# A change to a kernel

A Trainium2 kernel in raw Bass. Each change is traced through the code before it is run; then its result is given, and at the end why.

## The inputs

From the reference program:

~~~python
D_MODEL = 1024
BATCH = 1
SEQ = 256
DEPTH = 2
D_FF = 2816
DN_HEADS = 4
DN_HEAD_DIM = 128
DN_KEY_DIM = DN_HEADS * DN_HEAD_DIM
DN_VAL_DIM = DN_HEADS * DN_HEAD_DIM
DN_CONV = 4
DN_CHUNK = 64
CV_CHANNELS = 512
CV_KERNEL = 31
MLA_HEADS = 4
MLA_Q_LORA = 384
MLA_KV_LORA = 256
MLA_NOPE = 128
MLA_ROPE = 64
MLA_V = 128
ATTN_BLOCK = 128
ROPE_THETA = 10000.0
N_BRANCHES = 3
DEEPNORM_ALPHA = (2 * DEPTH) ** 0.25
DEEPNORM_BETA = (8 * DEPTH) ** -0.25
NORM_EPS = 1e-5
IN_SIZES = (DN_KEY_DIM, DN_KEY_DIM, DN_VAL_DIM, DN_VAL_DIM, DN_HEADS, DN_HEADS,
            2 * CV_CHANNELS, MLA_Q_LORA, MLA_KV_LORA, MLA_ROPE, N_BRANCHES * D_MODEL)
D_IN = sum(IN_SIZES)
N_MIXERS = 2
CONV_WIDTH = 3
ATTN_GROUPS = ((128, 1), (512, 4), (2048, 16))
N_GROUPS = len(ATTN_GROUPS)
HEADS_PER_GROUP = 5
HEAD_DIM = 64
ATTN_WIDTH = N_GROUPS * HEADS_PER_GROUP * HEAD_DIM
N_EXPERTS = 8
TOP_K = 2
D_FF_EXPERT = 2816
RMS_EPS = 1e-6
N_EVEN = (DEPTH + 1) // 2
N_ODD = DEPTH // 2
def setup_inputs(seed=0):
    out = dict(first_inputs(seed))
    for name, value in second_inputs(seed + 1).items():
        if name != "x":
            out[name + "_2"] = value
    return out
def setup_inputs(seed=0):
    import zlib
    import numpy as np
    out = dict(_drawn_inputs(seed))
    spreads = {}
    factors = {'b_gate': 8.0,
     'dn_a_log': 2.888,
     'dn_norm_w': 18.223,
     'cv_glu_b': 7.794,
     'cv_dw_b': 6.033,
     'cv_ln_g': 8.0,
     'cv_ln_b': 8.0,
     'cv_b_pw2': 4.579,
     'mla_q_norm_w': 8.0,
     'mla_kv_norm_w': 8.0}
    for name, (base, spread) in spreads.items():
        noise = np.random.default_rng([zlib.crc32(name.encode()), seed]).standard_normal(out[name].shape)
        drawn = base * np.exp(spread * noise) if base else spread * noise
        out[name] = jnp.asarray(drawn.astype(out[name].dtype))
    for name, factor in factors.items():
        out[name] = (out[name] * factor).astype(out[name].dtype)
    return out
~~~

## The kernel

This version passes the check below. Parts that the changes do not touch are left out, as marked.

~~~python
from contextlib import ExitStack
import numpy as np
import concourse.bass as bass
from concourse import mybir
F32 = mybir.dt.float32
F32R = mybir.dt.float32r
I32 = mybir.dt.int32
ALU = mybir.AluOpType
ACT = mybir.ActivationFunctionType
AX = mybir.AxisListType
P = 128
SEQ, D, DEPTH = 256, 1024, 2
TT = SEQ // P
KD = D // P
FF, FSTEP = 2816, 256
NS = FF // FSTEP
FB = FSTEP // P
HEADS, HD, CHUNK = 4, 128, 64
CV, TAPS = 512, 31
CB = CV // P
QL, KVL, NOPE, ROPE, VD = 384, 256, 128, 64, 128
# ... lines 22 to 24 left out
LN_EPS, RMS_EPS, L2_EPS = 1e-5, 1e-6, 1e-6
# ... lines 26 to 40 left out
FFN_LAYER = 2 * NS
MIX_USES = 20
LN_LAYER = 3
ROW_GATE, ROW_CONV, ROW_GLU, ROW_DWB, ROW_LNG, ROW_LNB, ROW_PW, ROW_QN, ROW_KVN, ROWS = (
# ... lines 45 to 72 left out
COLUMN_USES, ROW_USES = (1, 2, 3, 4, 8, 9, 10, 11, 12, 13), (5, 6)
BRANCH_USES, OUT_USES = (14, 16, 17), (18, 19)
SPLIT_USES = sorted(COLUMN_USES + ROW_USES + BRANCH_USES + OUT_USES)
# ... lines 76 to 78 left out
OUT_PARTS = 10
SECOND_COLUMNS, SECOND_ROWS = (1, 2, 3, 4, 5), (9, 10, 11, 12, 13)
SECOND_SPLITS = SECOND_COLUMNS + SECOND_ROWS
# ... lines 82 to 107 left out
PANEL_WORDS = max(sum(-(-rows // P) * cols for _, rows, cols in [(m, r, c) for m, _, r, _, c in pieces])
# ... lines 109 to 116 left out
def build(nc, a, out):
    with ExitStack() as ctx:
# ... lines 119 to 122 left out
        def v3(tile, at, *dims):
            n = int(np.prod(dims))
            piece = tile[:, at:at + n]
            if len(dims) == 1:
                return piece
            names = "abcd"[:len(dims)]
            return piece.rearrange(f"p ({' '.join(names)}) -> p {' '.join(names)}", **dict(zip(names, dims)))
        weights_at = -(-nc.sbuf_base // 32) * 32
        gate_w = sb("gate_w", [P, KD, FSTEP])
        up_w = sb("up_w", [P, KD, FSTEP])
        down_w = sb("down_w", [P, FB, D])
# ... lines 134 to 147 left out
        pcol = sb("pcol", [P, ROWS])
# ... lines 149 to 173 left out
        panel_rest = [nc.alloc_sbuf_tensor_at(f"panel_rest{i}", [P, PANEL_WORDS], F32R, offset=panel_at[i]) for i in range(2)]
# ... lines 175 to 179 left out
        banks = ctx.enter_context(nc.psum_tensor("banks", [P, 8, 512], F32))
        acc = banks[:, 0:4, :].rearrange("p (t n) c -> p t (n c)", t=TT)
        act_t = v3(ffn_tmp, FB * SEQ, FB, SEQ)
        mod_w = v3(mod_unit, 0, KD, MOD_COLS)
        def parts(at, step, *dims):
            return [v3(ffn_arena, at + j * step, *dims) for j in range(2)]
# ... lines 186 to 191 stand in the diff
            return (cols // P, D) if name[0] == "d" else (KD, cols)
        def expert_tile(name, rest=False):
            dims = expert_shape(name)
            if name == "d5":
                return v3(mod_rest if rest else mod_sum, 1024, *dims)
# ... lines 197 to 207 left out
        inv_t = v3(arena, 7168, TT, HEADS, P)
        v_beta = v3(arena, 8192, TT, HEADS, HD)
# ... lines 210 to 222 left out
        k_dec = v3(arena, 15408, TT, HEADS, HD)
        oT_parts = [v3(ffn_arena, at, HEADS, SEQ) for at in (15408, 2048)]
        qk_sq = v3(arena, 16432, 4, HEADS, HD)
        u_tok = v3(arena, 16432, TT, HEADS, HD)
        wT = v3(arena, 17456, TT, HEADS, P)
        states = [v3(arena, 18480, HEADS, HD), v3(arena, 13360, HEADS, HD)]
# ... lines 229 to 234 left out
        cvT = v3(mod_unit, 1024, CB, SEQ)
        cv_parts = parts(2048, 1024, CB, SEQ)
# ... lines 237 to 243 left out
        q_rot = v3(arena, 9472, TT, HEADS, ROPE)
        qrT = v3(arena, 9984, 2, SEQ)
        k_rot = v3(arena, 10496, TT, 2, ROPE)
        krT = v3(arena, 10752, SEQ)
# ... lines 248 to 251 left out
        moT_parts = [v3(ffn_arena, at, HEADS, SEQ) for at in (15104, 6144)]
# ... lines 253 to 309 left out
        gate_in, up_in, down_in, mod_in = sem("gate_in"), sem("up_in"), sem("down_in"), sem("mod_in")
        gate_done, up_done, down_done = sem("gate_done"), sem("up_done"), sem("down_done")
        gate_high, up_high, down_high = sem("gate_high"), sem("up_high"), sem("down_high")
        gate_low, up_low, down_low = sem("gate_low"), sem("up_low"), sem("down_low")
# ... lines 314 to 335 left out
        join_done, uw_done, uw_copied = sem("join_done"), sem("uw_done"), sem("uw_copied")
        read_done, v_new_ready, o_done, o_copied = sem("read_done"), sem("v_new_ready"), sem("o_done"), sem("o_copied")
        write_done, state_ready = sem("write_done"), sem("state_ready")
        o_var, o_std, o_ready, o_turned = sem("o_var"), sem("o_std"), sem("o_ready"), sem("o_turned")
        out_high, out_low = sem("out_high"), sem("out_low")
# ... lines 341 to 343 left out
        y_done, y_merged = sem("y_done"), sem("y_merged")
        lora_var, lora_std, lora_norm, lora_turned, lora_ready = (
            sem("lora_var"), sem("lora_std"), sem("lora_norm"), sem("lora_turned"), sem("lora_ready"))
        up_pair, up_taken, qv_done, v_taken, q_rotated = sem("up_pair"), sem("up_taken"), sem("qv_done"), sem("v_taken"), sem("q_rotated")
        rot_turned, rot_ready = sem("rot_turned"), sem("rot_ready")
        score_done, max_ready, exp_ready, prob_ready = sem("score_done"), sem("max_ready"), sem("exp_ready"), sem("prob_ready")
        probT_done, probT_ready, mo_done = sem("probT_done"), sem("probT_ready"), sem("mo_done")
# ... lines 351 to 370 left out
        def expert_done(i, name, before=False):
            return i * E_LOADS + load_number(name) + 1 - (E_LOADS if before else 0)
        def expert_half(i, name, h, before=False):
# ... lines 374 to 616 left out
        def _(pool):
# ... lines 618 to 654 left out
            for l in range(DEPTH):
                pool.wait_ge(z_taken, l + 1)
# ... lines 657 to 667 stand in the diff
            for g in range(AG):
# ... lines 669 to 671 left out
        mm = nc.tensor.matmul
        def turn(out, tile):
            k = tile.shape[0]
            return nc.tensor.transpose(out, tile, ident[0:k, 0:k])
# ... lines 676 to 685 left out
        def ffn_gate(pe, n, s, ffn_in=ffn_in):
            pe.wait_ge(gate_low, n + s + 2)
            pe.wait_ge(silu_done, n + s + 1)
            ffn_in(4, gate_parts).then_inc(gate_done, 1)
# ... lines 690 to 693 left out
        def down_block(units, weights, f, t, start, stop):
            for c in range(2):
# ... lines 696 to 704 stand in the diff
                    for f in range(FB):
                        last = down_block(units, weights, f, t, False, s == NS - 1 and f == FB - 1)
                    if t == TT - 1:
                        last.then_inc(down_done, 1)
                    elif s == NS - 1:
                        last.then_inc(tile_done, 1)
        def ffn_down(pe, n, s, first=False, final=False, units=unit_parts, weights=down_parts, width=SEQ):
            pe.wait_ge(down_low, n + s + 2)
            pe.wait_ge(act_ready, n + s + 1)
            for f in range(FB):
# ... lines 715 to 721 stand in the diff
            ffn_gate(pe, n, 1)
            ffn_up(pe, n, 1)
            ffn_down(pe, n, 0, first=True)
            with pe.Fori(2, NS - 1) as s:
                ffn_gate(pe, n, s)
                ffn_up(pe, n, s)
# ... lines 728 to 734 stand in the diff
                for t in range(TT):
# ... lines 736 to 740 left out
        def expert_in_pe(pe, i, name, bank, skipped=0, first=False):
# ... lines 742 to 750 left out
        def expert_gate_pe(pe, i, s, step, first=False):
# ... lines 752 to 845 left out
        act_fn = nc.scalar.activation
        def panel_high(act, n, s, landed_, done, tile, weights, high):
            act.wait_ge(landed_, (n + s) * 16 + 16)
            act.wait_ge(done, n + s + 1)
            for half in halves(tile):
                act_fn(weights[0][:, half, :], tile[:, half, :], ACT.Copy).then_inc(high, 1)
# ... lines 852 to 872 left out
        def silu_act(act, n, s, width):
# ... lines 874 to 884 stand in the diff
                    down_act(act, n, s)
                act.wait_ge(unit_ready, n + s + 2)
                act_fn((last_unit_parts if final else unit_parts)[0], act_t, ACT.Copy).then_inc(unit_high, 1)
            up_act(act, n, 0)
            with act.Fori(0, NS - 1) as s:
                step(s)
            step(NS - 1, True)
        def expert_high_act(act, i, name, skipped=0, which=(0, 1)):
            loads, own = slot_loads(name)
            extra = 1 if E_SLOT[name] in (E_SLOT["g0"], E_SLOT["u0"]) else 0
            tile, high = expert_tile(name), expert_high(name)
            at = E_ORDER.index(name) - 3
            whole = E_ORDER[at] in E_NARROW and name not in E_NARROW
            for h in which:
# ... lines 899 to 902 left out
                act_fn(high[:, half, :], tile[:, half, :], ACT.Copy).then_inc(expert_hi, 1 if h else 1 + skipped)
        def expert_silu_act(act, i, s, step, width):
            act.wait_ge(expert_used, expert_half(i, f"g{s}", 1))
            act.wait_ge(unit_ready, step + 1)
            act_fn(ffn_tmp[:, 0:width], banks[:, 4, 0:width], ACT.Silu).then_inc(silu_done, 1)
# ... lines 908 to 912 left out
        def expert_act(act, i, weigh_act, gathered_act, slots_act, last=False):
# ... lines 914 to 944 left out
        def std_act(act, m, eps, tiles=range(TT)):
            for t in tiles:
                act.wait_ge(var_ready, m * TT - TT + t + 1)
                act_fn(spread[:, t, 0:1], moments[:, t, 1:2], ACT.Sqrt, bias=eps).then_inc(std_ready, 1)
# ... lines 949 to 965 left out
        def panel_low(dve, n, s, high, tile, weights, low):
            for i, half in enumerate(halves(tile)):
                dve.wait_ge(high, (n + s) * 2 + i + 1)
                last = tt(weights[1][:, half, :], tile[:, half, :], weights[0][:, half, :].bitcast(F32), ALU.subtract)
            last.then_inc(low, 1)
        def gate_vec(dve, n, s):
            panel_low(dve, n, s, gate_high, gate_w, gate_parts, gate_low)
# ... lines 973 to 976 left out
        def x_low_vec(dve, f, x=x_parts, width=SEQ):
            for i, half in enumerate(halves(HT)):
                dve.wait_ge(x_high, f * 2 + i + 1)
                tt(x[1][:, half, :], HT[:, half, 0:width], x[0][:, half, :].bitcast(F32), ALU.subtract).then_inc(x_low, 1)
        def turned_vec(dve, f):
            dve.wait_ge(x_high, f * 2 + 1)
            tt(x_parts[1][:, :, 0:P], turned_tile(0), x_parts[0][:, :, 0:P].bitcast(F32), ALU.subtract).then_inc(x_low, 1)
            dve.wait_ge(x_half, f + 1)
            tt(x_parts[1][:, 0:4, P:], turned_tile(1)[:, 0:4, :], x_parts[0][:, 0:4, P:].bitcast(F32), ALU.subtract)
            dve.wait_ge(x_high, f * 2 + 2)
            tt(x_parts[1][:, 4:8, P:], turned_tile(1)[:, 4:8, :], x_parts[0][:, 4:8, P:].bitcast(F32), ALU.subtract).then_inc(x_low, 1)
        def unit_vec(dve, n, s, width):
# ... lines 989 to 995 stand in the diff
                if m is not None and not final:
                    mod_vec(dve, m, s + 1, bass.ds(s * MOD_COLS + MOD_COLS, MOD_COLS))
                elif m is not None:
                    mod_vec(dve, m, NS, slice(NS * MOD_COLS, 3 * D))
# ... lines 1000 to 1006 stand in the diff
                    down_vec(dve, n, s)
                units = last_unit_parts if final else unit_parts
                dve.wait_ge(unit_high, n + s + 1)
                tt(units[1], act_t, units[0].bitcast(F32), ALU.subtract).then_inc(act_ready, 1)
            up_vec(dve, n, 0)
            if m is not None:
                mod_vec(dve, m, 0, slice(0, MOD_COLS))
            gate_vec(dve, n, 1)
            unit_vec(dve, n, 0, FB * SEQ)
            up_vec(dve, n, 1)
            if m is not None:
                mod_vec(dve, m, 1, slice(MOD_COLS, 2 * MOD_COLS))
            down_vec(dve, n, 0)
            dve.wait_ge(unit_high, n + 1)
            tt(unit_parts[1], act_t, unit_parts[0].bitcast(F32), ALU.subtract).then_inc(act_ready, 1)
            with dve.Fori(1, NS - 1) as s:
                step(s)
            step(NS - 1, True)
        def expert_low_vec(dve, i, name, skipped=0, which=(0, 1)):
            tile, rest, high = expert_tile(name), expert_tile(name, True), expert_high(name)
            for h in which:
                half = halves(tile)[h]
                dve.wait_ge(expert_hi, (E_AT + expert_done(i, name)) * 2 - 1 + h)
                tt(rest[:, half, :], tile[:, half, :], high[:, half, :].bitcast(F32), ALU.subtract).then_inc(expert_lo, 1 if h else 1 + skipped)
# ... lines 1031 to 1039 left out
        def expert_vec(dve, i, last=False):
# ... lines 1041 to 1096 left out
        def mixer_pe(pe, l):
# ... lines 1098 to 1104 left out
            def half_ready(q):
                pe.wait_ge(half_low, l * MIX_HALVES + q + 1)
                return mix_half(q)[:0:-1]
# ... lines 1108 to 1249 left out
            for t in range(TT):
                for b in range(CB):
                    last = turn(banks[:, 4 + t, b * P:(b + 1) * P], cv_acc[:, b, t * P:(t + 1) * P])
            last.then_inc(cv_turned, 1)
# ... lines 1254 to 1260 stand in the diff
            last.then_inc(uw_done, 1)
# ... lines 1262 to 1266 left out
            def out_half(bank, use, src, j, half):
                weights = half_ready(2 * SPLIT_USES.index(use) + j // 2)
                b = 2 * (j % 2) + half
                for k in range(4):
                    last = split_mm(banks[:, bank + j, half * SEQ:(half + 1) * SEQ], [w[:, k, b * P:(b + 1) * P] for w in weights],
                                    [v[:, k, :] for v in src], k == 0, k == 3)
                return last
# ... lines 1274 to 1293 stand in the diff
                src = v_new if c else u_tok
                if c < 3:
                    for h in range(HEADS):
                        last = mm(banks[:, 2, h * HD:(h + 1) * HD], k_dec[r, t, h, :], src[r, t, h, :], start=True, stop=True)
                    last.then_inc(write_done, 1)
                if c == 1:
                    pe.wait_ge(o_copied, l * 4 + c)
                for h in range(HEADS):
                    if c:
# ... lines 1303 to 1309 stand in the diff
                bank = (0, 0, 1, 2, 2)[b]
                at = (0, SEQ, 0, 0, SEQ)[b]
                for t in range(TT):
                    last = turn(banks[:, bank, at + t * P:at + (t + 1) * P], lora[:, t, b * P:(b + 1) * P])
# ... lines 1314 to 1331 left out
            for j in range(4):
                pe.wait_ge(y_merged, l * 12 + j + 1)
                src, w, kb = (cqT, uq_h, QB) if j < 2 else (ckvT, ukv_h, KVB)
                for half in range(2):
                    h = 2 * (j % 2) + half
                    for k in range(kb):
# ... lines 1338 to 1357 stand in the diff
                if t == 0:
                    return banks[:, 4 + 3 * (h % 2), (h // 2) * P:(h // 2 + 1) * P]
                return banks[:, 5 + h % 2, (h // 2) * SEQ:(h // 2 + 1) * SEQ]
            for two in range(2):
# ... lines 1362 to 1369 left out
            pe.wait_ge(out_low, l * OUT_PARTS + 4)
# ... lines 1371 to 1374 left out
            for h in range(HEADS):
                for i in range(3):
                    src = first_s[:, h, :] if i == 0 else second_s[:, h, (i - 1) * P:i * P]
                    last = turn(banks[:, 4 + (h * 3 + i) // 4, ((h * 3 + i) % 4) * P:((h * 3 + i) % 4 + 1) * P], src)
            last.then_inc(probT_done, 1)
# ... lines 1380 to 1392 stand in the diff
                    for k in range(4):
                        if t == 0 and k % 2 == 0:
                            half_ready(2 * SPLIT_USES.index(18 + i) + k // 2)
                            pe.wait_ge(out_low, l * OUT_PARTS + 6 + (4 * i + k) // 2 + 1)
                        weights = mix_half(2 * SPLIT_USES.index(18 + i) + k // 2)[:0:-1]
# ... lines 1398 to 1402 left out
        def param_act(act, l):
# ... lines 1404 to 1406 left out
            act_fn(dwcol[:, 0:TAPS * CB], banks[:, 5, P:P + TAPS * CB], ACT.Copy).then_inc(param_ready, 1)
        def mixer_act(act, l):
            def copy(out, src):
                return act_fn(out, src, ACT.Copy)
            def flat(ap):
                return ap.rearrange("p a b -> p (a b)")
            def high(q):
# ... lines 1414 to 1416 left out
                else:
                    act.wait_ge(panel_in_second[use % 2], l * SECOND_LAYER[use % 2] + 16 * (sum(u % 2 == use % 2 for u in SPLIT_USES[:q // 2]) + 1))
                if 11 <= q < 15:
                    act.wait_ge(half_used, l * 4 + q - 10)
                elif 27 <= q < 30:
                    act.wait_ge(y_done, l * 12 + 2 * (q - 26))
# ... lines 1423 to 1429 stand in the diff
                copy(dst, raw_).then_inc(half_high, 1)
            def gate_pair(i):
                act.wait_ge(pair_done, l * 22 + (i if i < 19 else 22))
                for half in range(2):
                    b = 2 * (i - 11) + half
                    dst = HT[:, b - KD, :] if KD <= b < 2 * KD else gates[:, b, :]
                    last = act_fn(dst, banks[:, 4 + i % 4, half * SEQ:(half + 1) * SEQ], ACT.Sigmoid,
                                  bias=pcol[:, ROW_GATE + b:ROW_GATE + b + 1])
                last.then_inc(pair_taken, 1)
            act.drain()
            copy(x_parts[0], HT[:]).then_inc(half_high, 1)
# ... lines 1441 to 1445 left out
            for i in range(6):
                act.wait_ge(pair_done, l * 22 + i + 1)
                copy(raw[:, 2 * i:2 * i + 2, 4:260], banks[:, 4 + i % 4, :].rearrange("p (a b) -> p a b", a=2)).then_inc(pair_taken, 1)
# ... lines 1449 to 1451 left out
            for i in range(6, 10):
                act.wait_ge(pair_done, l * 22 + i + 1)
                for half in range(2):
                    b = 2 * (i - 6) + half
                    dst = glu_a[:, b, :] if b < CB else glu_s[:, b - CB, :]
                    last = act_fn(dst, banks[:, 4 + i % 4, half * SEQ:(half + 1) * SEQ], ACT.Identity if b < CB else ACT.Sigmoid,
                                  bias=pcol[:, ROW_GLU + b:ROW_GLU + b + 1])
# ... lines 1459 to 1530 left out
            for i in range(5):
                for t in range(TT):
# ... lines 1533 to 1535 left out
                    copy(turn_b[:, t, :, :].rearrange("p h c -> p (h c)"), banks[:, t, :]).then_inc(turn_copied, 1)
# ... lines 1537 to 1541 left out
                    gate_pair(18 + i)
            act.wait_ge(lora_var, l + 1)
# ... lines 1544 to 1566 stand in the diff
                dst = cqT[:, b, :] if b < QB else ckvT[:, b - QB, :]
                last = act_fn(dst, banks[:, bank, at:at + SEQ], ACT.Identity, scale=pcol[:, ROW_QN + b:ROW_QN + b + 1], bias=0.0)
            last.then_inc(lora_ready, 1)
            act.wait_ge(o_var, l + 1)
            act_fn(o_scale, o_sum, ACT.Sqrt, scale=1.0 / HD, bias=LN_EPS).then_inc(o_std, 1)
# ... lines 1572 to 1574 left out
            for t in range(TT):
                last = copy(v_tok[:, t, :], banks[:, t, :])
            last.then_inc(v_taken, 1)
            for j in range(4):
# ... lines 1579 to 1590 stand in the diff
                for i, tile in enumerate((first_s, second_s)):
                    c = 4 * i + h
                    last = act_fn(tile[:, h, :], tile[:, h, :], ACT.Exp, scale=MLA_SCALE, bias=s_max[:, c:c + 1], accum_out=s_sum[:, c:c + 1])
            act.drain().then_inc(exp_ready, 1)
            high(29)
            act.wait_ge(probT_done, l + 1)
# ... lines 1597 to 1605 stand in the diff
                act.wait_ge(y_merged, l * 12 + 8 + j + 1)
                copy(merged_parts[0][:, 2 * j:2 * j + 2, :], merged[:, 2 * j:2 * j + 2, :]).then_inc(out_high, 1)
            high(32)
            high(33)
        def mixer_vec(dve, l):
# ... lines 1611 to 1614 left out
            def low(first, last):
                for q in range(first, last):
                    raw_, rest, high = mix_half(q)
                    dve.wait_ge(half_high, l * MIX_SPLITS + q + 2)
                    tt(rest, raw_, high.bitcast(F32), ALU.subtract).then_inc(half_low, 1)
            dve.wait_ge(half_high, l * MIX_SPLITS + 1)
            tt(x_parts[1], HT[:], x_parts[0].bitcast(F32), ALU.subtract).then_inc(mix_low, 1)
# ... lines 1622 to 1663 left out
            def taps(first, last):
                for j in range(first, last):
                    dve.drain()
                    for b in range(CB):
                        w = dwcol[:, CB * j + b:CB * j + b + 1]
                        src = glu_pad[:, b, 2 + j:2 + j + SEQ]
                        if j == 0:
                            ts(cv_acc[:, b, :], src, w, pcol[:, ROW_DWB + b:ROW_DWB + b + 1], ALU.mult, ALU.add)
                        else:
                            stt(cv_acc[:, b, :], src, w, cv_acc[:, b, :], ALU.mult, ALU.add)
# ... lines 1674 to 1682 stand in the diff
            dve.drain()
# ... lines 1684 to 1753 left out
            tt(inv8, one(ident[:]).to_broadcast([P, TT * HEADS, P]), inv8, ALU.subtract).then_inc(inv_start, 1)
# ... lines 1755 to 1770 left out
            for i in range(5):
# ... lines 1772 to 1774 left out
                for t in range(TT):
                    dve.wait_ge(join_done, l * 10 + 2 * i + t + 1)
                    if i < 4:
                        f = inv[:, t, :, :].rearrange("p h c -> p (h c)")
# ... lines 1779 to 1788 stand in the diff
            dve.wait_ge(cv_turned, l + 1)
# ... lines 1790 to 1807 left out
            low(24, 25)
# ... lines 1809 to 1814 stand in the diff
                    b = 2 * j + half
                    last = stt(merged[:, b, :], banks[:, 4 + j, half * SEQ:(half + 1) * SEQ], pcol[:, ROW_PW + b:ROW_PW + b + 1],
                               HT[:, b, :], ALU.add, ALU.mult)
                last.then_inc(y_merged, 1)
            for c in range(4):
                t, r = c // 2, slice((c % 2) * CHUNK, (c % 2 + 1) * CHUNK)
                if c:
# ... lines 1822 to 1827 stand in the diff
                        nc.vector.tensor_copy(states[0].rearrange("p h c -> p (h c)"), banks[:, 2, :]).then_inc(state_ready, 1)
                    else:
                        for h in range(HEADS):
                            last = stt(states[c % 2][:, h, :], states[(c + 1) % 2][:, h, :], chunk_e[:, 4 * c + h:4 * c + h + 1], banks[:, 2, h * HD:(h + 1) * HD],
# ... lines 1832 to 1845 stand in the diff
            sq8 = square.rearrange("p t (h c) -> p (t h) c", h=HEADS)
# ... lines 1847 to 1859 left out
            def merge(j, first_y, first_gate, bank):
                dve.wait_ge(y_done, l * 12 + first_y + j + 1)
# ... lines 1862 to 1864 left out
                tt(m, m, branch, ALU.add).then_inc(y_merged, 1)
# ... lines 1866 to 1884 left out
            dve.drain().then_inc(q_rotated, 1)
            low(27, 28)
            for i in range(2):
                two = slice(2 * i, 2 * i + 2)
# ... lines 1889 to 1911 left out
            low(29, 30)
# ... lines 1913 to 1919 stand in the diff
            merge(0, 8, 2 * KD, 4)
# ... lines 1921 to 1936 left out
        def _(pe):
# ... lines 1938 to 1944 left out
            turn(banks[:, 3, 160:164], small[0:2 * TT, 192:192 + P]).then_inc(setup_turned, 1)
            for l in range(DEPTH):
                n = l * FFN_LAYER
                turn_h(pe, l * 6, mod=l * 2 - 1 if l else None)
                ffn_pe(pe, n, l * 2)
                pe.wait_ge(const_ready, 2)
# ... lines 1951 to 1957 stand in the diff
                for t in range(TT):
# ... lines 1959 to 1989 left out
            for use in SECOND_COLUMNS:
                for j in range(2):
# ... lines 1992 to 1994 left out
                    weights = second_half_ready(2 * SECOND_SPLITS.index(use) + j)
# ... lines 1996 to 2117 left out
        def _(act):
# ... lines 2119 to 2124 left out
            for l in range(DEPTH):
# ... lines 2126 to 2131 left out
                ffn_act(act, n)
                std_act(act, l * LN_LAYER + 1, 4 * LN_EPS, [0])
                ht_act(act, l * 12 + 4, 0)
                param_act(act, l)
# ... lines 2136 to 2151 stand in the diff
                        act.wait_ge(norm_done, 2 * NORMS + t + 1)
# ... lines 2153 to 2156 left out
                    act_fn(spread[:, t, 0:1], moments[:, t, 1:2], ACT.Sqrt, scale=1.0 / D, bias=RMS_EPS).then_inc(std_ready, 1)
# ... lines 2158 to 2162 left out
            def norm_act(j):
                for q in (0, 2):
                    act.wait_ge(turned, 4 * (NORMS + j) + q + 1)
                    for half in range(2):
                        b = 2 * q + half
                        last = act_fn(HT[:, b, :], banks[:, 4 + q, half * SEQ:(half + 1) * SEQ], ACT.Identity,
                                      scale=mod_scale[:, b:b + 1], bias=mod_col[:, 24 * j + b:24 * j + b + 1])
                    last.then_inc(ht_ready, 1)
                grow_act(j)
            def norm_high_act(j):
                for q in range(4):
# ... lines 2174 to 2176 left out
                    for half in range(2):
                        b = 2 * q + half
                        last = act_fn(x_parts[0][:, b, :], banks[:, 4 + q, half * SEQ:(half + 1) * SEQ], ACT.Identity,
                                      scale=mod_scale[:, b:b + 1], bias=mod_col[:, 24 * j + b:24 * j + b + 1])
# ... lines 2181 to 2186 left out
            def second_high(q):
# ... lines 2188 to 2192 left out
                first = 2 * len(SECOND_COLUMNS)
# ... lines 2194 to 2259 left out
            def gathered_blocks(blocks):
                for b in blocks:
                    last = act_fn(HT[:, b, 0:P], banks[:, 6 + b // 4, (b % 4) * P:(b % 4 + 1) * P], ACT.Identity,
                                  scale=mod_scale[:, b:b + 1], bias=mod_col[:, 72 + b:73 + b])
# ... lines 2264 to 2294 left out
        def _(dve):
# ... lines 2296 to 2311 left out
            for l in range(DEPTH):
                n = l * FFN_LAYER
                if l == 0:
                    gate_vec(dve, n, 0)
                turned_vec(dve, l * 2)
                if l:
                    dve.wait_ge(mod_col_done, l * 2)
# ... lines 2319 to 2327 stand in the diff
            def norm_tile(j, t):
# ... lines 2329 to 2353 left out
            def second_low(first, last):
                for q in range(first, last):
                    raw_, rest, high = second_half(q)
                    dve.wait_ge(half_high, DEPTH * MIX_SPLITS + q + (2 if q < 2 * len(SECOND_COLUMNS) else 3))
                    tt(rest, raw_, high.bitcast(F32), ALU.subtract).then_inc(half_low, 1)
# ... lines 2359 to 2376 left out
            for i in range(4):
                two = slice(2 * i, 2 * i + 2)
# ... lines 2379 to 2644 left out
~~~

## The check

Each version is built for the chip and then run in the instruction-level simulator with its race detector on. The run must end, and the outputs must be finite and agree with the reference within bounds. A version can fail by a data race, a semaphore race, a deadlock, NaN or inf, wrong values, a read of memory that it has not written, or a refusal by the build. The simulator fills memory that was never written with NaN and refuses most reads of bytes that still belong to an earlier tile.

## Change 1, to the kernel above

~~~diff
--- before.py
+++ after.py
@@ -186,6 +186,7 @@
         gate_parts, up_parts, down_parts = parts(6144, 2048, KD, FSTEP), parts(10240, 2048, KD, FSTEP), parts(14336, 2048, FB, D)
         x_parts, unit_parts = parts(2048, 2048, KD, SEQ), parts(0, 512, FB, SEQ)
         last_down_parts, last_unit_parts = parts(6144, 2048, FB, D), parts(10240, 512, FB, SEQ)
+        LAST_DOWN = [[v3(t, 0, FB, D) for t in panel_rest], last_down_parts]
         slot_x_parts, slot_unit_parts = parts(18432, 1024, KD, P), parts(20480, 512, E_WIDTH // P, P)
         def expert_shape(name):
             cols = expert_cols(int(name[1]))
@@ -657,11 +658,6 @@
                 z = z_tok.rearrange("p t (h v) -> p (t h) v", h=HEADS)
                 nc.gpsimd.tensor_tensor(z, z, norm_row[:].rearrange("p (o v) -> p o v", o=1).to_broadcast([P, TT * HEADS, HD]),
                                         ALU.mult).then_inc(z_scaled, 1)
-                for first in (l * FFN_LAYER + NS, l * FFN_LAYER + FFN_LAYER)[:2 if l + 1 < DEPTH else 1]:
-                    for i, half in enumerate((slice(0, KD // 2), slice(KD // 2, KD))):
-                        pool.wait_ge(gate_high, first * 2 + i + 1)
-                        last = nc.gpsimd.tensor_tensor(gate_parts[1][:, half, :], gate_w[:, half, :], gate_parts[0][:, half, :].bitcast(F32), ALU.subtract)
-                    last.then_inc(gate_low, 1)
             pool.wait_ge(angle_ready, 1)
             nc.gpsimd.memset(band[:, 0, :, :], 0.0)
             keep(band[:, 0, 1, :], ALU.is_ge, [[1, P]], 0, -1, MASKED)
@@ -696,9 +692,9 @@
                 last = split_mm(banks[:, 2 * t + c, :], [u[:, f, t * P:(t + 1) * P] for u in units],
                                 [w[:, f, c * 512:(c + 1) * 512] for w in weights], start, stop)
             return last
-        def ffn_down_last(pe, n):
-            for t in range(TT):
-                for s, units, weights in ((NS - 2, unit_parts, down_parts), (NS - 1, last_unit_parts, last_down_parts)):
+        def ffn_down_last(pe, n, last_down):
+            for t in range(TT):
+                for s, units, weights in ((NS - 2, unit_parts, down_parts), (NS - 1, last_unit_parts, last_down)):
                     if t == 0:
                         pe.wait_ge(down_low, n + s + 2)
                         pe.wait_ge(act_ready, n + s + 1)
@@ -715,7 +711,7 @@
                 for t in range(width // P):
                     last = down_block(units, weights, f, t, first and f == 0, final and f == FB - 1)
             last.then_inc(down_done, 1)
-        def ffn_pe(pe, n, f):
+        def ffn_pe(pe, n, f, last_down=last_down_parts):
             pe.wait_ge(x_low, f * 2 + 2)
             ffn_gate(pe, n, 0)
             ffn_up(pe, n, 0)
@@ -728,7 +724,7 @@
                 ffn_down(pe, n, s - 1)
             ffn_gate(pe, n, NS - 1)
             ffn_up(pe, n, NS - 1)
-            ffn_down_last(pe, n)
+            ffn_down_last(pe, n, last_down)
         def gather_pe(pe, i, in_halves=False):
             pe.wait_ge(pick_ready, i + 1)
             for b in range(KD):
@@ -874,11 +870,11 @@
             act.wait_ge(gate_done, n + s + 2)
             act.wait_ge(unit_ready, n + s + 1)
             act_fn(ffn_tmp[:, 0:width], banks[:, 4, 0:width], ACT.Silu).then_inc(silu_done, 1)
-        def ffn_act(act, n):
+        def ffn_act(act, n, last_down=last_down_parts):
             def step(s, final=False):
                 silu_act(act, n, s, FB * SEQ)
                 if final:
-                    panel_high(act, n, s, down_in, gate_done, down_w, last_down_parts, down_high)
+                    panel_high(act, n, s, down_in, gate_done, down_w, last_down, down_high)
                 else:
                     gate_act(act, n, s + 1)
                     up_act(act, n, s + 1)
@@ -989,7 +985,7 @@
             dve.wait_ge(silu_done, n + s + 2)
             dve.wait_ge(up_done, n + s + 2)
             tt(v3(ffn_tmp, FB * SEQ, width), ffn_tmp[:, 0:width], banks[:, 5, 0:width], ALU.mult).then_inc(unit_ready, 1)
-        def ffn_vec(dve, n, m=None):
+        def ffn_vec(dve, n, m=None, last_down=last_down_parts):
             def step(s, final=False):
                 if not final:
                     gate_vec(dve, n, s + 1)
@@ -1000,7 +996,7 @@
                     dve.drain().then_inc(mod_summed, 1)
                 dve.drain()
                 if final:
-                    panel_low(dve, n, s, down_high, down_w, last_down_parts, down_low)
+                    panel_low(dve, n, s, down_high, down_w, last_down, down_low)
                 unit_vec(dve, n, s, FB * SEQ)
                 if not final:
                     up_vec(dve, n, s + 1)
@@ -1254,7 +1250,8 @@
             pe.wait_ge(step_done, l * 10 + 10)
             for t in range(TT):
                 for h in range(HEADS):
-                    mm(banks[:, t, h * HD:(h + 1) * HD], inv_t[:, t, h, :], v_beta[:, t, h, :], start=True, stop=True)
+                    last = mm(banks[:, t, h * HD:(h + 1) * HD], inv_t[:, t, h, :], v_beta[:, t, h, :], start=True, stop=True)
+            last.then_inc(uw_done, 1)
             for t in range(TT):
                 for h in range(HEADS):
                     last = mm(banks[:, 2 + t, h * P:(h + 1) * P], k_beta[:, t, h, :], inv_t[:, t, h, :], start=True, stop=True)
@@ -1274,20 +1271,21 @@
             def out_pair(bank, use, src, j):
                 out_half(bank, use, src, j, 0)
                 out_half(bank, use, src, j, 1).then_inc(y_done, 1)
-            pe.wait_ge(uw_copied, l + 1)
             for c in range(4):
                 t, r = c // 2, slice((c % 2) * CHUNK, (c % 2 + 1) * CHUNK)
                 state = states[(c + 1) % 2]
+                if c < 2:
+                    pe.wait_ge(uw_copied, l * 2 + c + 1)
                 if c:
                     pe.wait_ge(state_ready, l * 3 + c)
                     for h in range(HEADS):
                         last = mm(banks[:, 0, h * HD:(h + 1) * HD], wT[:, t, h, :], state[:, h, :], start=True, stop=True)
                     last.then_inc(read_done, 1)
-                    if c == 1:
+                    if c == 2:
                         pe.wait_ge(out_low, l * OUT_PARTS + 2)
-                    last = out_half(4, 14, cv_parts, (c - 1) // 2, (c - 1) % 2)
-                    if c == 2:
-                        last.then_inc(y_done, 1)
+                        out_half(4, 14, cv_parts, 0, 0)
+                    elif c == 3:
+                        out_half(4, 14, cv_parts, 0, 1).then_inc(y_done, 1)
                     pe.wait_ge(v_new_ready, l * 3 + c)
                     if c > 1:
                         pe.wait_ge(o_copied, l * 4 + c)
@@ -1303,7 +1301,7 @@
                         mm(banks[:, 1, h * HD:(h + 1) * HD], e_row[:, t, h, :], state[:, h, :], start=True, stop=False)
                     last = mm(banks[:, 1, h * HD:(h + 1) * HD], qk[:, t, h, :], src[:, t, h, :], start=not c, stop=True)
                 last.then_inc(o_done, 1)
-            out_half(4, 14, cv_parts, 1, 1).then_inc(y_done, 1)
+            out_pair(4, 14, cv_parts, 1)
             pe.wait_ge(lora_norm, l + 1)
             pe.wait_ge(o_copied, l * 4 + 4)
             for b in range(QB + KVB):
@@ -1338,20 +1336,21 @@
                         last = mm(banks[:, 4 + j, half * SEQ:(half + 1) * SEQ], w[:, k, h, 0:NOPE], src[:, k, :],
                                   start=k == 0, stop=k == kb - 1)
                 last.then_inc(up_pair, 1)
+                if j == 1:
+                    pe.wait_ge(q_rotated, l + 1)
+                    for i in range(2):
+                        for t in range(TT):
+                            turn(banks[:, 2, i * SEQ + t * P:i * SEQ + (t + 1) * P],
+                                 q_rot[:, t, 2 * i:2 * i + 2, :].rearrange("p h c -> p (h c)"))
+                    for t in range(TT):
+                        last = turn(banks[:, 3, t * P:(t + 1) * P], k_rot[:, t, :, :].rearrange("p h c -> p (h c)"))
+                    last.then_inc(rot_turned, 1)
             pe.wait_ge(v_taken, l + 1)
             pe.wait_ge(o_ready, l + 1)
             for h in range(HEADS):
                 for t in range(TT):
                     last = turn(banks[:, h // 2, (h % 2) * SEQ + t * P:(h % 2) * SEQ + (t + 1) * P], o_tok[:, t, h, :])
             last.then_inc(o_turned, 1)
-            pe.wait_ge(q_rotated, l + 1)
-            for j in range(2):
-                for t in range(TT):
-                    turn(banks[:, 2, j * SEQ + t * P:j * SEQ + (t + 1) * P],
-                         q_rot[:, t, 2 * j:2 * j + 2, :].rearrange("p h c -> p (h c)"))
-            for t in range(TT):
-                last = turn(banks[:, 3, t * P:(t + 1) * P], k_rot[:, t, :, :].rearrange("p h c -> p (h c)"))
-            last.then_inc(rot_turned, 1)
             pe.wait_ge(up_taken, l * 4 + 4)
             pe.wait_ge(rot_ready, l + 1)
             def score_bank(h, t):
@@ -1380,13 +1379,24 @@
             out_half(0, 16, oT_parts, 3, 1).then_inc(y_done, 1)
             pe.wait_ge(probT_ready, l + 1)
             for h in range(HEADS):
-                dst = banks[:, 4 + h // 2, (h % 2) * SEQ:(h % 2 + 1) * SEQ]
+                if h == 0:
+                    pe.wait_ge(y_merged, l * 12 + 6)
+                dst = banks[:, h // 2, (h % 2) * SEQ:(h % 2 + 1) * SEQ]
                 mm(dst[:, 0:P], v_tok[:, 0, h * VD:(h + 1) * VD], probT[:, h, 0, :], start=True, stop=True)
                 for kt in range(TT):
                     last = mm(dst[:, P:], v_tok[:, kt, h * VD:(h + 1) * VD], probT[:, h, 1 + kt, :], start=kt == 0, stop=kt == TT - 1)
-            last.then_inc(mo_done, 1)
+                if h % 2:
+                    last.then_inc(mo_done, 1)
+            high, rest = half_ready(2 * SPLIT_USES.index(17))
+            pe.wait_ge(out_high, l * OUT_PARTS + 6)
+            for k in range(4):
+                mm(banks[:, 4, 0:SEQ], high[:, k, 0:P], moT_parts[0][:, k, :], start=k == 0, stop=False)
+                mm(banks[:, 4, 0:SEQ], rest[:, k, 0:P], moT_parts[0][:, k, :], start=False, stop=False)
             pe.wait_ge(out_low, l * OUT_PARTS + 6)
-            for j in range(4):
+            for k in range(4):
+                mm(banks[:, 4, 0:SEQ], high[:, k, 0:P], moT_parts[1][:, k, :], start=False, stop=k == 3)
+            out_half(4, 17, moT_parts, 0, 1).then_inc(y_done, 1)
+            for j in range(1, 4):
                 out_pair(4, 17, moT_parts, j)
             for i in range(2):
                 for t in range(TT):
@@ -1423,7 +1433,7 @@
                 elif q >= 32:
                     act.wait_ge(y_done, l * 12 + 12)
                 elif q >= 30:
-                    act.wait_ge(mo_done, l + 1)
+                    act.wait_ge(mo_done, l * 2 + 2)
                 elif q > 2:
                     act.wait_ge(pair_done, l * 22 + (q if q < 11 else q - 4))
                 raw_, _, dst = mix_half(q)
@@ -1544,23 +1554,29 @@
             act_fn(lora_scale, lora_ms, ACT.Sqrt, bias=LN_EPS).then_inc(lora_std, 1)
             act.wait_ge(cv_var, l + 1)
             act_fn(cv_scale, cv_mom[:, :, 1], ACT.Sqrt, bias=LN_EPS).then_inc(cv_std, 1)
-            act.wait_ge(uw_done, l + 1)
-            for t in range(TT):
-                copy(u_tok[:, t, :, :].rearrange("p h c -> p (h c)"), banks[:, t, :])
+            act.wait_ge(uw_done, l * 2 + 1)
+            for t in range(TT):
+                last = copy(u_tok[:, t, :, :].rearrange("p h c -> p (h c)"), banks[:, t, :])
+            last.then_inc(uw_copied, 1)
+            act.wait_ge(uw_done, l * 2 + 2)
             for t in range(TT):
                 last = copy(wT[:, t, :, :].rearrange("p h c -> p (h c)"), banks[:, 2 + t, :])
             last.then_inc(uw_copied, 1)
             act.wait_ge(cv_back, l + 1)
-            for i in range(2):
-                for dst in (cvT, cv_parts[0]):
-                    for b in (2 * i, 2 * i + 1):
-                        last = act_fn(dst[:, b, :], banks[:, 6 + i, (b % 2) * SEQ:(b % 2 + 1) * SEQ], ACT.Silu,
-                                      scale=pcol[:, ROW_LNG + b:ROW_LNG + b + 1], bias=pcol[:, ROW_LNB + b:ROW_LNB + b + 1])
-                last.then_inc(out_high, 1)
+            def cv_silu(dst, i):
+                for b in (2 * i, 2 * i + 1):
+                    last = act_fn(dst[:, b, :], banks[:, 6 + i, (b % 2) * SEQ:(b % 2 + 1) * SEQ], ACT.Silu,
+                                  scale=pcol[:, ROW_LNG + b:ROW_LNG + b + 1], bias=pcol[:, ROW_LNB + b:ROW_LNB + b + 1])
+                return last
+            cv_silu(cvT, 0)
             for c in range(4):
                 r = slice((c % 2) * CHUNK, (c % 2 + 1) * CHUNK)
                 act.wait_ge(o_done, l * 4 + c + 1)
                 copy(o_tok[r, c // 2, :, :].rearrange("p h c -> p (h c)"), banks[r, 1, :]).then_inc(o_copied, 1)
+                if c == 0:
+                    cv_silu(cv_parts[0], 0).then_inc(out_high, 1)
+                    cv_silu(cvT, 1)
+                    cv_silu(cv_parts[0], 1).then_inc(out_high, 1)
             act.wait_ge(lora_turned, l + 1)
             for b in range(QB + KVB):
                 bank, at = (0, 0, 1, 2, 2)[b], (0, SEQ, 0, 0, SEQ)[b]
@@ -1579,12 +1595,13 @@
                 act.wait_ge(up_pair, l * 4 + j + 1)
                 dst = qnT if j < 2 else knT
                 copy(flat(dst[:, 2 * (j % 2):2 * (j % 2) + 2, :]), banks[:, 4 + j, :]).then_inc(up_taken, 1)
+                if j == 1:
+                    act.wait_ge(rot_turned, l + 1)
+                    copy(flat(qrT), banks[:, 2, :])
+                    copy(krT, banks[:, 3, 0:SEQ]).then_inc(rot_ready, 1)
             act.wait_ge(o_turned, l + 1)
             for i in range(2):
                 copy(flat(oT_parts[0][:, 2 * i:2 * i + 2, :]), banks[:, i, :]).then_inc(out_high, 1)
-            act.wait_ge(rot_turned, l + 1)
-            copy(flat(qrT), banks[:, 2, :])
-            copy(krT, banks[:, 3, 0:SEQ]).then_inc(rot_ready, 1)
             high(28)
             act.wait_ge(max_ready, l + 1)
             for h in range(HEADS):
@@ -1597,9 +1614,9 @@
             for i in range(3):
                 last = copy(probT.rearrange("p h i c -> p (h i c)")[:, i * 512:(i + 1) * 512], banks[:, 4 + i, :])
             last.then_inc(probT_ready, 1)
-            act.wait_ge(mo_done, l + 1)
             for i in range(2):
-                copy(flat(moT_parts[0][:, 2 * i:2 * i + 2, :]), banks[:, 4 + i, :]).then_inc(out_high, 1)
+                act.wait_ge(mo_done, l * 2 + i + 1)
+                copy(flat(moT_parts[0][:, 2 * i:2 * i + 2, :]), banks[:, i, :]).then_inc(out_high, 1)
             high(30)
             high(31)
             for j in range(4):
@@ -1674,9 +1691,9 @@
             low(10, 11)
             taps(0, 3)
             low(11, 12)
-            taps(3, 12)
+            taps(3, 11)
             low(12, 14)
-            taps(12, 13)
+            taps(11, 13)
             dve.wait_ge(lora_taken, l + 1)
             for t in range(TT):
                 tt(soft_x[:, 4 * t:4 * t + 4], logits[:, t, 0:HEADS], head_rows[:, HEADS:], ALU.add)
@@ -1779,10 +1796,10 @@
                         tt(f, f, banks[:, 2 + t, :], ALU.subtract)
                     f = inv_t[:, t, :, :].rearrange("p h c -> p (h c)")
                     tt(f, f, banks[:, t, :], ALU.subtract).then_inc(step_done, 1)
-                if i == 1:
+                if i == 0:
                     low(23, 24)
                 if i < 4:
-                    taps((22, 26, 29, 30)[i], (26, 29, 30, TAPS)[i])
+                    taps((22, 25, 29, 30)[i], (25, 29, 30, TAPS)[i])
                     done = dve.drain()
                     if i == 3:
                         done.then_inc(cv_conv, 1)
@@ -1809,6 +1826,9 @@
             def out_low_vec(n, dst, src, high_):
                 dve.wait_ge(out_high, l * OUT_PARTS + n)
                 tt(dst, src, high_.bitcast(F32), ALU.subtract).then_inc(out_low, 1)
+            def cv_low(i):
+                two = slice(2 * i, 2 * i + 2)
+                out_low_vec(i + 1, cv_parts[1][:, two, :], cvT[:, two, :], cv_parts[0][:, two, :])
             def cv_merge(j):
                 dve.wait_ge(y_done, l * 12 + j + 1)
                 for half in range(2):
@@ -1822,6 +1842,8 @@
                     dve.wait_ge(read_done, l * 3 + c)
                     tt(v_new[r, t, :, :].rearrange("p h c -> p (h c)"), u_tok[r, t, :, :].rearrange("p h c -> p (h c)"),
                        banks[r, 0, :], ALU.subtract).then_inc(v_new_ready, 1)
+                    if c == 1:
+                        cv_low(0)
                 if c < 3:
                     dve.wait_ge(write_done, l * 3 + c + 1)
                     if c == 0:
@@ -1832,14 +1854,11 @@
                                        ALU.mult, ALU.add)
                         last.then_inc(state_ready, 1)
                     dve.drain()
-                if c == 0:
-                    for i in range(2):
-                        two = slice(2 * i, 2 * i + 2)
-                        out_low_vec(i + 1, cv_parts[1][:, two, :], cvT[:, two, :], cv_parts[0][:, two, :])
-                elif c == 1:
+                if c == 1:
+                    cv_low(1)
+                elif c == 2:
                     low(25, 26)
-                elif c == 2:
-                    cv_merge(0)
+            cv_merge(0)
             cv_merge(1)
             dve.wait_ge(o_copied, l * 4 + 4)
             o8 = o_tok.rearrange("p t h c -> p (t h) c")
@@ -1913,7 +1932,7 @@
             merge(3, 4, 0, 0)
             for i in range(2):
                 two = slice(2 * i, 2 * i + 2)
-                out_low_vec(5 + i, moT_parts[1][:, two, :], banks[:, 4 + i, :].rearrange("p (h s) -> p h s", h=2), moT_parts[0][:, two, :])
+                out_low_vec(5 + i, moT_parts[1][:, two, :], banks[:, i, :].rearrange("p (h s) -> p h s", h=2), moT_parts[0][:, two, :])
             def merged_low(j):
                 two = slice(2 * j, 2 * j + 2)
                 out_low_vec(7 + j, merged_parts[1][:, two, :], merged[:, two, :], merged_parts[0][:, two, :])
@@ -1951,7 +1970,7 @@
                 mixer_pe(pe, l)
                 turn_h(pe, l * 6 + 4, fill=4)
                 spin(0, 1)
-                ffn_pe(pe, n + NS, l * 2 + 1)
+                ffn_pe(pe, n + NS, l * 2 + 1, LAST_DOWN[l])
             pe.wait_ge(norm_done, DEPTH * 6 + 1)
             mod_pe(pe, 2 * DEPTH - 1, banks[:, 0, 0:24]).then_inc(mod_col_done, 1)
             def norm_pe(j):
@@ -2136,16 +2155,13 @@
                 std_act(act, l * LN_LAYER + 1, 4 * LN_EPS, [1])
                 ht_act(act, l * 12 + 4, 1)
                 mixer_act(act, l)
-                std_act(act, l * LN_LAYER + 2, LN_EPS, [0])
                 gate_act(act, n + NS, 0)
-                std_act(act, l * LN_LAYER + 2, LN_EPS, [1])
+                std_act(act, l * LN_LAYER + 2, LN_EPS)
                 turned_act(act, l * 12 + 8)
-                ffn_act(act, n + NS)
-                std_act(act, l * LN_LAYER + 3, 4 * LN_EPS, [0])
+                ffn_act(act, n + NS, LAST_DOWN[l])
                 if l + 1 < DEPTH:
-                    act.wait_ge(down_done, n + 2 * NS + 1)
                     gate_act(act, n + FFN_LAYER, 0)
-                std_act(act, l * LN_LAYER + 3, 4 * LN_EPS, [1])
+                std_act(act, l * LN_LAYER + 3, 4 * LN_EPS)
             def rms_act(j, tiles=range(TT)):
                 for t in tiles:
                     if j == 0:
@@ -2319,9 +2335,12 @@
                 ffn_vec(dve, n, l * 2)
                 layer_norm(dve, l * LN_LAYER + 1, 2 * ALPHA, (down_done, n + NS + 1))
                 mixer_vec(dve, l)
+                gate_vec(dve, n + NS, 0)
                 layer_norm(dve, l * LN_LAYER + 2, ALPHA, (mix_done, l + 1))
                 turned_vec(dve, l * 2 + 1)
-                ffn_vec(dve, n + NS, l * 2 + 1)
+                ffn_vec(dve, n + NS, l * 2 + 1, LAST_DOWN[l])
+                if l + 1 < DEPTH:
+                    gate_vec(dve, n + FFN_LAYER, 0)
                 if l == DEPTH - 1:
                     norm_start(0)
                 layer_norm(dve, l * LN_LAYER + 3, 2 * ALPHA, (down_done, n + 2 * NS + 1))
~~~

### Trace

1. Hunks in order.
- 186: names `LAST_DOWN`, made of two 2048-word views of `panel_rest` for layer 0 and `last_down_parts` for layer 1.
- 657: Pool's `gate_low` subtractions go.
- 696 to 1000: `last_down` is passed through PE, ACT and DVE.
- 1254: a first `uw_done` after banks 0,1, so two per layer.
- 1274: the wait on `uw_copied` moves into the chunk loop as `l * 2 + c + 1` for c < 2; the conv output halves shift by one chunk.
- 1303: `out_pair` for j=1.
- 1338: the rotary turns move up behind j == 1, in banks 2,3.
- 1380: the `mo` products go to banks 0,1, with two `mo_done`; the first use 17 product is split by part.
- 1423: the wait for q 30,31 becomes `l * 2 + 2`.
- 1544: ACT copies `u_tok`, increments, waits for the second `uw_done`, copies `wT`, increments; the conv SiLU is spread out.
- 1579, 1597: ACT follows the rotary and `mo` moves.
- 1674, 1779: taps are regrouped, and `low(23, 24)` moves to i == 0.
- 1809 to 1832: `cv_low` and `cv_merge` are rearranged.
- 1913: DVE reads banks 0,1.
- 1951, 2136, 2319: `LAST_DOWN[l]`, `gate_vec` on DVE, and the ACT order change.

2. `LAST_DOWN`: does the last down panel fit and is it written first? FB*D = 2*1024 = 2048 words. `out_half` reads weight halves of 4 k-blocks by 512 columns, 2048 words, so a panel of that size exists in the passing code. `panel_high` writes `weights[0]`, `panel_low` writes `weights[1]`, and PE waits `down_low`. All three engines receive the same `LAST_DOWN[l]`. Where `panel_at` points is left out, so an alias there is not decidable.

3. Why the dropped `down_done` wait could matter: `gate_act(act, n + FFN_LAYER, 0)` writes 6144 to 8191, and `gate_vec` writes 8192 to 10239. For l=0 the final down matmuls read `unit_parts` 0 to 1023, `down_parts` 14336 to 18431, `last_unit_parts` 10240 to 11263 and `panel_rest`. None lies in 6144 to 10239. The old clash was `last_down_parts` at 6144, which layer 0 no longer uses there.

4. `gate_low` producers: the removed Pool loop covered panels n+NS for both layers and n+FFN_LAYER for l=0, three in all. DVE gains `gate_vec(dve, n + NS, 0)` twice and `gate_vec(dve, n + FFN_LAYER, 0)` once. Counts agree. Is there a cycle with the layer norm? DVE waits `gate_high` before `layer_norm`; ACT now runs `gate_act` before every `std_act`, so ACT does not need `var_ready` first. No cycle on those lines. The early `gate_act` is no longer behind a norm step that followed `tile_done`; it stands behind `high(33)`, whose `y_done` wait of l*12+12 covers the reads of `moT_parts[1]` at 6144. The place of `merged_parts` is left out, so that part stays open.

5. Now the `uw` exchange, layer 0. PE first writes banks 0,1 from `inv_t` and `v_beta`, and `uw_done` becomes 1. It then writes `mm(banks[:, 2 + t, h * P:(h + 1) * P], k_beta...)`, banks 2 and 3, and `uw_done` becomes 2. ACT waits for 1, copies banks 0,1 to `u_tok`, and `uw_copied` becomes 1. It waits for 2, copies banks 2,3 to `wT`, and `uw_copied` becomes 2. ACT reading banks 0,1 beside PE writing banks 2,3 is in different banks, which is fine.

6. PE at c=0: `pe.wait_ge(uw_copied, l * 2 + c + 1)` is a wait for 1. The `if c:` block is skipped, so neither `state_ready`, `v_new_ready` nor `o_copied` is awaited. Next is `src = v_new if c else u_tok`, then `last = mm(banks[:, 2, h * HD:(h + 1) * HD], k_dec[r, t, h, :], src[r, t, h, :], start=True, stop=True)` for four heads. That overwrites all 512 columns of bank 2. Has ACT read bank 2 by then? Its `wT` copy for t=0 reads `banks[:, 2, :]`, and its completion is announced only by `uw_copied` = 2. PE asks for that at c=1, after the write.

7. Can another edge close it? Lines 1262 to 1266 stand between the second `uw_done` and the loop; they are left out. On ACT, the printed increments between the first `uw_copied` and the `wT` copy are none: `last.then_inc(uw_copied, 1)`, `act.wait_ge(uw_done, l * 2 + 2)`, then the copies. An order would have to pass through an ACT signal issued after the copy, and the next one is `uw_copied` itself, the old wait for which was deleted at line 1277. `cv_std` precedes both copies. So no printed edge orders ACT's read of bank 2 before PE's write. PE's own order does not help, since ACT is another engine. The Trainium skill's page "PSUM — Partial Sum Buffer" says that a TensorE write and a ScalarE read in one bank and quadrant at once is a collision, not arbitrated, and that software must guard by bank. The same gap recurs in layer 1: the wait is for 3, the copy signals 4.

8. Could it be only a matter of values? If PE wins, `wT` for t=0 holds the state update product; if ACT wins, values are right. Either way the pair is unordered, and the race detector meets it at c=0 of layer 0.

9. The remaining chunk order: c=2 waits `out_low` l*10+2. DVE gives `cv_low(0)` after `v_new_ready` of c=1 and `cv_low(1)` after c=1's state. ACT raises `out_high` 1 and 2 after `o_copied` of c=0. PE's `o_done` for c=0 needs nothing from DVE's c=1, so there is no cycle.

10. Rotary move: PE waits `q_rotated` after j=1, while ACT copies j=0,1 of `up_pair` and then waits `rot_turned`. DVE's lines before `q_rotated` are left out, so this stays as printed. Banks 2,3 are read by ACT before `rot_ready`, which the scores await.

11. `mo` in banks 0,1: bank 0 held the use 16 outputs. PE waits `y_merged` l*12+6 after h==0 is entered. The merges before `merge(3, 4, 0, 0)` are partly left out. `mo_done` rises twice per layer, with waits l*2+1 and l*2+2 matching. In the first use 17 product, the high-part terms wait `out_high` l*10+6, the low-part terms `out_low` l*10+6; `start` is set only at k == 0 of the first group, `stop` at the end.

12. Weighing: one fault is found on printed lines, the bank 2 overwrite at c=0 against ACT's `wT` copy, present in both layers. It depends on no unseen size. The unseen aliases of `panel_rest` and `merged_parts` are only possible faults and come later. The forecast is that the run stops on a data race in PSUM bank 2 in layer 0's mixer.

Verdict before the run: it fails with a data race (chance of passing: 5 in 100).

### Result

The version failed with a data race.

~~~text
PsumBankConflict: PSUM bank conflict (core 0): PE WRITE(banks) and the earlier Activation READ(banks) both use PSUM bank 2, partitions 0-31, and nothing orders them: the earlier instruction is Activation instruction #220 and engine PE is only synchronized with Activation instructions through #219.
Prior Instruction I-11243 : ACT Activation wait:S[uw_done]>=2 out=[dt.float32@arena_set+17456:[[21552, 128], [1, 512]]] in=[dt.float32@banks_set+1024:[[4096, 128], [1, 512]], 0, 1, 0] func=ActivationFunctionType.Copy 
Current Instruction I-3389 :  PE Matmult wait:S[uw_copied]>=1 out=[dt.float32@banks_set+1024:[[4096, 128], [1, 128]]] in=[dt.float32@arena_set+16432:[[21552, 64], [1, 128]], dt.float32@arena_set+15408:[[21552, 64], [1, 128]]] start_tensor_calc=True stop_tensor_calc=True tile_size=(64, 128) tile_position=(0, 0) 
~~~

## Trying a fix

Steps 6 and 7 found this: PE's matmul into `banks` at +1024, bank 2, holds only `uw_copied` >= 1, while Activation #220, the t=0 `wT` copy, is announced by the second increment. The repair makes c=0 await `l * 2 + 2`, for both layers.

~~~diff
--- before.py
+++ after.py
@@ -1275,6 +1275,6 @@
                 t, r = c // 2, slice((c % 2) * CHUNK, (c % 2 + 1) * CHUNK)
                 state = states[(c + 1) % 2]
-                if c < 2:
-                    pe.wait_ge(uw_copied, l * 2 + c + 1)
+                if c == 0:
+                    pe.wait_ge(uw_copied, l * 2 + 2)
                 if c:
                     pe.wait_ge(state_ready, l * 3 + c)
~~~

The second `uw_copied` of a layer follows both `wT` copies, so the writes to bank 2 come after ACT's reads. ACT needs only the second `uw_done`, issued earlier, so no cycle arises. The split of `uw_done` stays, and c=1 needs no wait of its own. The risk is a later fault that this one hid, such as an alias of `panel_rest` or `merged_parts`; the printed counts agree, so a pass is likelier. Chance of passing: 80 in 100.

The patched version passed the check.

The run confirms that the patch cures the race and that no cycle follows; the patched version was not run on a chip. It adds more order than needed. PE's c = 0 now waits for both `wT` copies, bank 3's included, so its early start is given up, while ACT's early `u_tok` copy stays. The c = 0 product into bank 1 could instead go first, behind `uw_copied` `l * 2 + 1`, with the full wait just before the bank 2 write (not run).

## Why change 1 failed

The rule is from the Trainium skill's page "PSUM — Partial Sum Buffer": TensorE writing and ScalarE reading one bank and quadrant at once collide without arbitration. In the kernel before the change, one `pe.wait_ge(uw_copied, l + 1)` ahead of the loop protected the bank, because ACT raised `uw_copied` only after both `wT` copies. A chip could therefore report the error and read wrong `wT` data (not run).

The trace in hindsight. Steps 5 to 7 decided it, and the message settles step 7's doubt about the left-out lines before the loop.

Step 4 is false in "ACT now runs `gate_act` before every `std_act`": the last norm of layer 1 has none, since that call sits under `if l + 1 < DEPTH`, and the `l * LN_LAYER + 1` norm of each layer follows `ffn_act(act, n)` with no such call. DVE's matching `gate_vec` has the same guard, and DVE has none between `ffn_vec(dve, n, l * 2)` and the `l * LN_LAYER + 1` norm, so no cycle arises.

Step 11's "bank 0 held the use 16 outputs" is short: `bank + j` gives banks 0 to 3, and `y_merged` l*12+6 covers banks 0 and 1.

Steps 2, 4, 10 and 11 left points that rest on unprinted lines open; the run of the patched version raised nothing there.

To carry over. When one completion signal is split so that a consumer can start earlier, list every PSUM bank that the consumer overwrites before its next wait, not only the data it reads, and check that the signals it has awaited by then cover every earlier access by another engine to the same bank and quadrants. The bytes that it overwrites in SBUF need the same check.
